# A change to a kernel

A Trainium2 kernel in Tile. Each change is traced through the code before it is run; then its result is given, and at the end why.

## The inputs

From the reference program:

~~~python
D_MODEL = 1024
BATCH = 1
SEQ = 512
DEPTH = 2
GRID_W = 64
NA_HEADS = 16
NA_HEAD_DIM = D_MODEL // NA_HEADS
NA_WIN_H = 8
NA_WIN_W = 16
MLA_HEADS = 16
MLA_Q_LORA = D_MODEL // 4
MLA_KV_LORA = D_MODEL // 8
MLA_NOPE = 64
MLA_ROPE = 32
MLA_V = 64
ROPE_THETA = 10000.0
Q_BLOCK = 128
FFN_DIM = 2816
N_EXPERTS = 8
TOP_K = 2
EXPERT_DIM = 1792
NORM_EPS = 1e-6
kernel_name = "hybrid_na_mla_moe_adaln_encoder"
_drawn_inputs = setup_inputs
def setup_inputs(seed: int = 0) -> dict:
    key = jax.random.key(seed)
    ks = iter(jax.random.split(key, 32))
    n_even = (DEPTH + 1) // 2
    n_odd = DEPTH // 2
    D = D_MODEL
    def nrm(shape, fan_in, mult=1.0):
        return jax.random.normal(next(ks), shape, jnp.float32) * (mult * fan_in ** -0.5)
    return {
        "x": jax.random.normal(next(ks), (BATCH, SEQ, D), jnp.float32),
        "c": jax.random.normal(next(ks), (BATCH, D), jnp.float32),
        "w_ada": nrm((DEPTH, D, 6 * D), D, 0.5),
        "b_ada": 0.02 * jax.random.normal(next(ks), (DEPTH, 6 * D), jnp.float32),
        "na_w_qkv": nrm((n_even, D, 3 * D), D),
        "na_rpb": 0.1 * jax.random.normal(next(ks), (n_even, NA_HEADS, 2 * NA_WIN_H - 1, 2 * NA_WIN_W - 1), jnp.float32),
        "na_w_o": nrm((n_even, D, D), D),
        "ffn_w_gu": nrm((n_even, D, 2 * FFN_DIM), D),
        "ffn_w_down": nrm((n_even, FFN_DIM, D), FFN_DIM),
        "mla_w_down": nrm((n_odd, D, MLA_Q_LORA + MLA_KV_LORA + MLA_ROPE), D),
        "mla_q_norm": 1.0 + 0.01 * jax.random.normal(next(ks), (n_odd, MLA_Q_LORA), jnp.float32),
        "mla_w_uq": nrm((n_odd, MLA_Q_LORA, MLA_HEADS * (MLA_NOPE + MLA_ROPE)), MLA_Q_LORA),
        "mla_kv_norm": 1.0 + 0.01 * jax.random.normal(next(ks), (n_odd, MLA_KV_LORA), jnp.float32),
        "mla_w_ukv": nrm((n_odd, MLA_KV_LORA, MLA_HEADS * (MLA_NOPE + MLA_V)), MLA_KV_LORA),
        "mla_w_o": nrm((n_odd, MLA_HEADS * MLA_V, D), MLA_HEADS * MLA_V),
        "moe_w_router": nrm((n_odd, D, N_EXPERTS), D),
        "moe_w_gu": nrm((n_odd, N_EXPERTS, D, 2 * EXPERT_DIM), D),
        "moe_w_down": nrm((n_odd, N_EXPERTS, EXPERT_DIM, D), EXPERT_DIM),
        "final_norm": 1.0 + 0.01 * jax.random.normal(next(ks), (D,), jnp.float32),
    }
def setup_inputs(seed=0):
    import zlib
    import numpy as np
    out = dict(_drawn_inputs(seed))
    spreads = {}
    factors = {'na_rpb': 5.34, 'mla_q_norm': 8.0, 'mla_kv_norm': 8.0, 'final_norm': 5.825}
    for name, (base, spread) in spreads.items():
        noise = np.random.default_rng([zlib.crc32(name.encode()), seed]).standard_normal(out[name].shape)
        drawn = base * np.exp(spread * noise) if base else spread * noise
        out[name] = __import__('jax').numpy.asarray(drawn.astype(out[name].dtype))
    for name, factor in factors.items():
        out[name] = (out[name] * factor).astype(out[name].dtype)
    return out
~~~

## The kernel

This version passes the check below. Parts that the changes do not touch are left out, as marked.

~~~python
from contextlib import ExitStack
import numpy as np
import concourse.bass as bass
import concourse.tile as tile
from concourse import mybir
from concourse.masks import make_identity
F32 = mybir.dt.float32
F32R = mybir.dt.float32r
I32 = mybir.dt.int32
AF = mybir.ActivationFunctionType
OP = mybir.AluOpType
AX = mybir.AxisListType
ET = mybir.EngineType
PSUM = bass.MemoryType.PSUM
DRAM = bass.MemoryType.DRAM
P = 128
S = 512
D = 1024
KD = D // P
NH = 16
HD = 64
FF = 2816
NE = 8
ED = 1792
CAP = 256
EPS = 1e-6
# ... lines 27 to 38 left out
MANUAL = True
AHEAD = 2
N_FIRST = 2
NKT = 3
MLA_POOL = 2
NQB = 4
FEW = 64
BG = 1, 2, 1, 0, 1, 1
NORM_A, NORM_B = 2, 5
NORM_AT = 4, 6
ALL = slice(0, S)
# ... lines 50 to 55 stand in the diff
        self.dbg = dbg
        pool = lambda name, bufs, **kw: ctx.enter_context(tc.tile_pool(name=name, bufs=bufs, **kw))
        self.consts = pool("consts", 1)
        self.big = pool("big", 3)
        self.rawp = pool("raw", N_RAW)
        self.splitp = pool("split", N_SPLIT)
        self.dram = pool("dram", 1, space=DRAM)
        self.Y = self.dram.tile([(NE - 1) * CAP, D], F32, name="Y")
        self.jobs = []
        self.done = {}
        self.emitted = 0
# ... lines 67 to 71 left out
        self.piece = self.pool_every = 0
    def add_slots(self, pool, n, big, raw_pool, n_raw):
        self.extra = pool
        self.slots = ["split"] * N_SPLIT + ["extra"] * n + ["big"] * big
# ... lines 76 to 79 left out
    def add_split(self, key, srcs, nk, cols, perm=None):
        self.jobs.append(("split", key, srcs, nk, cols, perm))
# ... lines 82 to 84 left out
    def need(self, key, ahead=1):
        while key not in self.done:
            self.emit()
        idx = self.done[key][2]
        n, extra = idx + 1, 0
# ... lines 90 to 96 left out
    def emit(self):
# ... lines 98 to 104 left out
        else:
            _, key, srcs, nk, cols, perm = job
            hi, lo = self.emit_split(srcs, nk, cols, perm, raw=self.loaded.pop(i, None))
            self.done[key] = (hi, lo, i)
    def preload(self, n, limit=None):
        for i in range(self.emitted + len(self.loaded), min(self.emitted + n, limit or len(self.jobs))):
            if self.jobs[i][0] == "adac":
                self.loaded[i] = self.load_ada_cols(*self.jobs[i][1])
            else:
                _, _, srcs, nk, _, _ = self.jobs[i]
                self.loaded[i] = self.load_raw(srcs, nk)
    def raw_tile(self, shape):
        n = int(np.prod(shape[1:]))
# ... lines 118 to 123 left out
        if len(shape) == 3:
            v = v.rearrange("p (a b) -> p a b", a=shape[1])
        return v
    def split_tiles(self, shape, pool=None):
        n = int(np.prod(shape[1:]))
# ... lines 129 to 132 left out
        if kind == "big":
            both = [self.big_split[:, i, 0:n] for i in range(2)]
# ... lines 135 to 137 left out
        return [v.rearrange("p (a b) -> p a b", a=shape[1]) for v in both]
    def load_raw(self, srcs, nk):
        raw = self.raw_tile([P, nk, sum(s.shape[-1] for _, s in srcs)])
        for c0, src in srcs:
            if len(src.shape) == 3:
# ... lines 143 to 145 left out
            self.nc.sync.dma_start(raw[:, :, c0:c0 + src.shape[2]], src)
        return raw
    def emit_split(self, srcs, nk, cols, perm=None, pool=None, raw=None):
# ... lines 149 to 151 left out
        w = raw.shape[-1]
        hi, lo = self.split_tiles([P, nk, cols], pool)
# ... lines 154 to 156 left out
        for _ in self.pieces(hi, lo, raw):
            pass
        return hi, lo
    def pieces(self, hi, lo, raw, early=0):
        nc = self.nc
        step = max(1, 1024 // raw.shape[-1])
        parts = [slice(a, min(raw.shape[1], a + step)) for a in range(0, raw.shape[1], step)]
        if early:
            for c in parts:
                nc.scalar.copy(hi[:, c], raw[:, c])
            yield
        for c in parts:
            if not early:
                nc.scalar.copy(hi[:, c], raw[:, c])
            self.piece += 1
            eng = nc.gpsimd if self.pool_every and self.piece % self.pool_every == 0 else nc.vector
            eng.tensor_tensor(lo[:, c], raw[:, c], hi[:, c].bitcast(F32), op=OP.subtract)
        yield
    def split_steps(self, job, raw):
        _, key, _, nk, cols, _ = job
        hi, lo = self.split_tiles([P, nk, cols])
        self.done[key] = (hi, lo, self.emitted)
        return self.pieces(hi, lo, raw, 1)
    def split_piece(self, hi, lo, src):
        self.nc.scalar.copy(hi, src)
        self.nc.vector.tensor_sub(lo, src, hi.bitcast(F32))
    def emit_ada(self, layer, which, j):
        nc = self.nc
        raw = self.raw_tile([P, 2, D])
        src = self.d["w_ada"][layer, :, which * D:(which + 1) * D].rearrange("(p j) n -> p j n", p=P)
        nc.sync.dma_start(raw, src[:, 2 * j:2 * j + 2, :])
        if j == 0:
            self.ada_acc = self.accp.tile([P, D], F32, name="ada_acc")
        acc = self.ada_acc
        for i in range(2):
# ... lines 192 to 194 left out
            else:
                nc.vector.scalar_tensor_tensor(acc, raw[:, i], c, acc, op0=OP.mult, op1=OP.add)
# ... lines 197 to 201 left out
    def ada_finish(self, acc, layer, which, m0, n):
        nc = self.nc
        for a in range(0, n, 4):
# ... lines 205 to 209 left out
            nc.vector.tensor_reduce(t[:, 0:c], ps[:, 0:c], axis=AX.X, op=OP.add)
            self.ada_add(t[:, 0:c], layer, which, m0 + a)
    def load_ada_cols(self, layer, which, b):
        raw = self.raw_tile([P, KD, 256])
        c0 = which * D + b * 256
        self.nc.sync.dma_start(raw, self.d["w_ada"][layer, :, c0:c0 + 256].rearrange("(p j) n -> p j n", p=P))
# ... lines 216 to 220 left out
        ps = self.mm.tile([P, S], F32, name="ada_ps", tag="mm")
# ... lines 222 to 227 left out
    def ada_columns(self):
        nc = self.nc
        for row, layer, which, b in self.ada_rows:
            ps = self.mm.tile([P, S], F32, name="ada_ps", tag="mm")
            for m in range(2):
                nc.tensor.matmul(ps[:, m:m + 1], row[:, m * P:(m + 1) * P], self.ones[:, 0:1], start=True, stop=True)
            self.ada_add(ps[:, 0:2], layer, which, 2 * b)
        self.ada_rows = []
    def ada_add(self, sums, layer, which, m0):
        c0 = (layer * 6 + which) * KD + m0
        col = self.mod[:, c0:c0 + sums.shape[1]]
        self.nc.vector.scalar_tensor_tensor(col, sums, 1.0 if which in (1, 4) else 0.0, col, op0=OP.add, op1=OP.add)
# ... lines 240 to 242 left out
    def proj(self, hi, lo, m, act_hi, act_lo, nk, cols=P, tok=ALL):
        ps = self.mm.tile([P, S], F32, name="mm", tag="mm")
        for k in range(nk):
            self.step(ps[0:cols], hi, lo, m * P, act_hi, act_lo, k, nk, tok)
        return ps
    def step(self, ps, hi, lo, c0, act_hi, act_lo, k, nk, tok=ALL):
        c = slice(c0, c0 + ps.shape[0])
        self.passes(ps[:, tok], hi[:, k, c], lo[:, k, c], act_hi[k][:, tok], act_lo[k][:, tok], k == 0, k == nk - 1)
    def passes(self, ps, ah, al, bh, bl, first, last):
        nc = self.nc
        nc.tensor.matmul(ps, ah, bh, start=first, stop=False)
        nc.tensor.matmul(ps, ah, bl, start=False, stop=False)
        nc.tensor.matmul(ps, al, bh, start=False, stop=last)
# ... lines 256 to 267 left out
        ps = self.mm.tile([P, S], F32, name="st_ps", tag="mm")
# ... lines 269 to 303 left out
        yield from self.rstd_steps([(acc, D)], eng=nc.vector)
# ... lines 305 to 322 left out
    def residual(self, xT, m, ps, layer, which, tok=ALL):
# ... lines 324 to 346 left out
        for _ in steps:
# ... lines 348 to 355 left out
    def setup(self):
# ... lines 357 to 366 left out
        self.ones = c.tile([P, P], F32, name="ones")
# ... lines 368 to 371 left out
        ps = self.mm.tile([P, S], F32, name="b_ps", tag="mm")
        nc.tensor.transpose(ps[:, 0:96], brow, self.ident[0:96, 0:96])
        nc.vector.tensor_copy(self.mod, ps[:, 0:96])
    def plan(self):
# ... lines 376 to 399 left out
        for g, (f0, f1) in enumerate(self.ffn_groups()):
            for f in range(f0, f1, 2):
                for t in range(2):
                    c0 = t * FF + f * P
# ... lines 404 to 409 left out
        wm = d["mla_w_down"][0]
# ... lines 411 to 445 left out
        if self.dbg is not None and name in self.d:
            self.nc.sync.dma_start(self.d[name], t)
    def na_phase(self):
        nc, tc, d = self.nc, self.tc, self.d
        with ExitStack() as es:
# ... lines 451 to 453 left out
            st = pool("na_static", 1)
# ... lines 455 to 483 left out
            with tc.manual_schedule(), tc.tile_pool(name="na_first", bufs=1, space=PSUM) as ps_f:
# ... lines 485 to 493 left out
                sums = self.x_stats(xT, self.new_big("squares"))
# ... lines 495 to 529 left out
            w2 = pool("na_w2", 2)
# ... lines 531 to 661 left out
    def ffn_phase(self, xT, hH, hL, norm):
        nc, tc = self.nc, self.tc
        with ExitStack() as es:
            pool = lambda name, bufs, **kw: es.enter_context(tc.tile_pool(name=name, bufs=bufs, **kw))
            ap = pool("ffn_a", 10)
            w2 = pool("ffn_w2", 2)
# ... lines 668 to 715 left out
    def mla_phase(self, xT, hH, hL, norm):
        nc, tc, d = self.nc, self.tc, self.d
        scale = 96.0 ** -0.5
        with ExitStack() as es:
            pool = lambda name, bufs, **kw: es.enter_context(tc.tile_pool(name=name, bufs=bufs, **kw))
            st = self.mlap = pool("mla_static", 1)
            w2 = pool("mla_w2", 2)
# ... lines 723 to 738 left out
            def latent(psums, tok):
                accs = [(a, n * P) for a, n in zip(sq, (2, 1))]
                parts = [(0, cq, 0), (0, cq, 1), (1, ckv, 0)]
# ... lines 742 to 764 left out
            XT = self.dram.tile([P, KD, S], F32, name="X2T")
# ... lines 766 to 856 left out
    def moe_plan(self):
        d = self.d
        for e in range(NE):
            wgu, wd = d["moe_w_gu"][0, e], d["moe_w_down"][0, e]
            for j in range(7):
                for t in range(2):
                    rows = wgu[t * 512:(t + 1) * 512]
# ... lines 864 to 868 left out
    def router(self, small, hp, ps_a, ps_b, ps_c, cst):
# ... lines 870 to 927 left out
        def rest(R, C, T, idx0, ps_y):
# ... lines 929 to 948 left out
            V.tensor_tensor(pw, pw, bc(mx, 2, 8), op=OP.mult)
            def chosen(name, val):
                out = small(name, 8)
                V.tensor_tensor(prod, sab, val, op=OP.mult)
                V.tensor_reduce(out, prod.rearrange("p c i e -> p (c i) e"), axis=AX.X, op=OP.add)
# ... lines 954 to 957 left out
            dest, wm, near = small("dest", 8, dt=I32), small("wm", 8), small("near", 8)
            q, r, col = small("q", 8), small("r", 8), small("col", 8)
            V.tensor_scalar(q, place, 128.0, None, op0=OP.is_ge)
            for lim in (256.0, 384.0):
                V.scalar_tensor_tensor(q, place, lim, q, op0=OP.is_ge, op1=OP.add)
            V.scalar_tensor_tensor(r, q, -128.0, place, op0=OP.mult, op1=OP.add)
            V.scalar_tensor_tensor(col, ce, 4.0, q, op0=OP.mult, op1=OP.add)
            yield
            ps = ps_y.tile([P, S], F32, name="y", tag="y")
            for t in range(4):
                nc.tensor.matmul(ps[:, 0:1], onehot[:, t].bitcast(F32), tokid[:, t:t + 1], start=t == 0, stop=t == 3)
            V.tensor_scalar(idx0[:, 1:2], ps[:, 0:1], -1.0, 0.0, op0=OP.add, op1=OP.max)
            yield
            R, C = (x.rearrange("p (n c) -> p n c", n=8) for x in (R, C))
            W = T[:, 256:272].rearrange("p (n c) -> p n c", n=8)
            here = iota[:, 4 * (NE - 1):4 * (NE - 1) + 2]
            for n in range(8):
                nc.gpsimd.tensor_scalar(R[:, n], iota, r[:, n:n + 1], None, op0=OP.is_equal)
                nc.gpsimd.tensor_scalar(C[:, n], iota[:, 0:32], col[:, n:n + 1], tokid[:, n % 4:n % 4 + 1], op0=OP.is_equal, op1=OP.mult)
                nc.gpsimd.tensor_scalar(W[:, n], here, col[:, n:n + 1], w[:, n:n + 1], op0=OP.is_equal, op1=OP.mult)
            yield
            ps = ps_y.tile([P, S], F32, name="y", tag="y")
            for n in range(8):
                nc.tensor.matmul(ps[:, 0:32], R[:, n].bitcast(F32), C[:, n].bitcast(F32), start=n == 0, stop=n == 7)
            for n in range(8):
                nc.tensor.matmul(ps[:, 32:34], R[:, n].bitcast(F32), W[:, n], start=n == 0, stop=n == 7)
            tab, idx, w_row = small("tab", 32), small("idx", 32, dt=I32), small("w_row", 2)
            V.tensor_scalar(tab, ps[:, 0:32], -1.0, None, op0=OP.add)
            V.tensor_scalar(idx, tab, 0.0, None, op0=OP.max)
            V.tensor_copy(w_row, ps[:, 32:34])
            yield
            V.scalar_tensor_tensor(wm, place, float(CAP), w, op0=OP.is_lt, op1=OP.mult)
            V.scalar_tensor_tensor(wm, ce, NE - 1.0, wm, op0=OP.is_lt, op1=OP.mult)
            V.tensor_scalar(near, place, CAP - 1.0, None, op0=OP.min)
            V.scalar_tensor_tensor(near, ce, float(CAP), near, op0=OP.mult, op1=OP.add)
            V.tensor_scalar(dest, near, (NE - 1.0) * CAP - 1.0, None, op0=OP.min)
            self.rt = dict(idx=idx, tab=tab, dest=dest, wm=wm, w=w, r=r, col=col, w_row=w_row)
            yield
        return logits, first_rows, rest
    def moe_phase(self, xT, oH, oL):
        nc, tc, d = self.nc, self.tc, self.d
        with ExitStack() as es:
            pool = lambda name, bufs, **kw: es.enter_context(tc.tile_pool(name=name, bufs=bufs, **kw))
            early = pool("moe_early", 1, side="right")
            HT = self.dram.tile([S, D], F32, name="HT")
            XT = self.dram.tile([S, D], F32, name="XT")
            self.GF = self.dram.tile([1, D], F32, name="GF")
            Y = self.Y
            cst = early.tile([P, 204], F32, name="cst")
            nc.scalar.dma_start(cst, d["moe_const"][:, P:])
            small = lambda name, *shape, dt=F32: early.tile([P, *shape], dt, name=name)
            idx0, cnt = small("idx0", 2, dt=I32), small("cnt", 9, dt=I32)
            with ExitStack() as hs:
# ... lines 1011 to 1014 left out
                h_tok = hp.tile([P, 4, D], F32, name="h_tok")
                onehot = hp.tile([P, 4, P], F32, name="onehot")
                gf = hp.tile([1, D], F32, name="gf")
                nc.scalar.dma_start(gf, d["b_ada"][1:2, 5 * D:6 * D])
                logits, first_rows, rest = self.router(small, hp, *(ps_r.tile([P, S], F32, name=n) for n in ("ra", "rb", "rc")), cst)
# ... lines 1020 to 1035 left out
                for _ in norm(HALVES[1]):
                    pass
                first_rows(onehot, idx0, cnt)
# ... lines 1039 to 1041 left out
                for h in range(2):
                    ps = self.mm.tile([P, S], F32, name="ada_ps", tag="mm")
                    nc.tensor.matmul(ps, self.ones, self.ada_acc[:, h * S:(h + 1) * S], start=True, stop=True)
# ... lines 1045 to 1048 left out
            st = pool("moe_static", 1)
            w1 = pool("moe_w1", 1)
            w2 = pool("moe_w2", 2)
            ps_gu = pool("moe_gu", 2, space=PSUM)
            ps_y = pool("moe_y", 2, space=PSUM)
            ps_t = pool("moe_t", 1, space=PSUM)
            ps_1 = pool("moe_1", 1, space=PSUM)
            second = [ps_1.tile([P, S], F32, name=f"second{i}") for i in range(2)]
# ... lines 1057 to 1060 left out
            A = st.tile([P, 14, 512], F32R, name="a")
            xb1 = st.tile([P, D], F32, name="xb1")
            act1 = st.tile([P, 256], F32, name="act1")
            up1 = st.tile([FEW, 256], F32, name="up1")
            he_all, self.big_split = (self.big.tile([P, *n], F32R, name=w, tag="big") for w, n in (("he", (KD, 512)), ("hilo", (2, 2048))))
            self.big_raw = self.big.tile([P, 2, 2048], F32, name="raws", tag="big")
            x_tok = self.big_raw.rearrange("p a (b c) -> p (a b) c", b=2)
            def gather(out, table, i, column):
                nc.gpsimd.indirect_dma_start(out=out, out_offset=None, in_=table,
                                             in_offset=bass.IndirectOffsetOnAxis(ap=i[:, column:column + 1], axis=0))
            def rows_tile():
                return w1.tile([P, D], F32, name="xb")
# ... lines 1073 to 1079 left out
            def store_part(x, ks, b, ps, n=P):
                src = ps[:, 0:(ks.stop - ks.start) * n].rearrange("p (k t) -> p k t", t=n)
                self.split_piece(part(x, ks, b, 0, n), part(x, ks, b, 1, n), src)
            def rows0(he, t, h, b=0, ps=None):
# ... lines 1084 to 1086 left out
                store_part(he, slice(4 * h, 4 * h + 4), b, ps)
            def rows1(he, spare):
                for h, ps in enumerate((tp1, spare)):
                    turn_rows(ps, xb1, h)
                    store_part(he, slice(4 * h, 4 * h + 4), 1, ps)
            def rows1_few(he, spare):
                for h, ps in enumerate((tp1, spare)):
                    for k in range(4):
                        c = (4 * h + k) * P
                        nc.tensor.transpose(ps[:, k * FEW:(k + 1) * FEW], xb1[0:FEW, c:c + P], self.ident[0:FEW, 0:FEW])
                    store_part(he, slice(4 * h, 4 * h + 4), 1, ps, FEW)
            def passes(ps, xh, xl, wh, wl, first, last):
                nc.tensor.matmul(ps, xh, wh, start=first, stop=False)
                nc.tensor.matmul(ps, xh, wl, start=False, stop=False)
                nc.tensor.matmul(ps, xl, wh, start=False, stop=last)
# ... lines 1102 to 1111 left out
            def store_turn(A, j, b, ps):
                store_part(A, slice(2 * j, 2 * j + 2), b, ps)
            def down(ps, A, b, i, w, cols=ALL):
                out = ps[:, cols]
                for k in range(4 * i, min(14, 4 * i + 4)):
                    x = [part(A, k, b, z) for z in range(2)]
                    passes(out, x[0], x[1], w[0][:, k - 4 * i, cols], w[1][:, k - 4 * i, cols], k == 0, k == 13)
            def out_rows(e, n, b, ps):
                yo = w2.tile([P, S], F32, name="yo")
                nc.scalar.copy(yo, ps)
                r0 = e * CAP + b * P
                nc.gpsimd.dma_start(Y[r0:r0 + P, n * S:(n + 1) * S], yo)
            def act_tile():
                return w2.tile([P, 256], F32, name="act0")
# ... lines 1126 to 1129 left out
            def few_swiglu(ps):
                a = act1[0:FEW]
                for c, t in enumerate((a, up1)):
                    nc.scalar.copy(t, ps[FEW:P, c * 256:(c + 1) * 256])
                for c, t in enumerate((a, up1)):
# ... lines 1135 to 1137 left out
            def few_turn():
                for i in range(2):
                    nc.tensor.transpose(tp1[:, i * FEW:(i + 1) * FEW], act1[0:FEW, i * P:(i + 1) * P], self.ident[0:FEW, 0:FEW])
            def few_store(A, j):
                store_part(A, slice(2 * j, 2 * j + 2), 1, tp1, FEW)
            def few_out(e, n, ps):
                gs = w2.tile([P, S], F32, name="yo")[0:FEW]
                nc.scalar.copy(gs, ps[FEW:P])
                nc.vector.tensor_add(gs, ps[0:FEW], gs)
                r0 = e * CAP + P
# ... lines 1148 to 1156 stand in the diff
                    R = act1[:, 0:P]
                    for n in range(8):
                        nc.vector.tensor_scalar(R, iota, self.rt["r"][:, n:n + 1], None, op0=OP.is_equal)
                        nc.vector.tensor_scalar(C, iota[:, 0:32], self.rt["col"][:, n:n + 1], self.rt["w"][:, n:n + 1], op0=OP.is_equal, op1=OP.mult)
                        nc.tensor.matmul(ps[:, 0:32], R, C, start=n == 0, stop=n == 7)
                    nc.vector.tensor_copy(tab2[0][:, 1], far(ps[:, 0:32]))
                    nc.vector.tensor_copy(tab2[1], tab2[0])
                    cur = tab2[0]
                    io = op.tile([P, 2], I32, name="io")
                    oh = self.big_split[:, 0, 0:2 * S].rearrange("p (b t) -> p b t", b=2)
                    with tc.For_i(0, NE, 1) as e:
                        ew = lambda name: d[name][0, bass.ds(e, 1)]
                        nc.vector.tensor_scalar(io, cur[:, 0, 0], 0.0, None, op0=OP.max)
                        he = he_all
                        for b in range(2):
                            t = rows_tile()
                            gather(t, HT, io, b)
                            for i in range(4):
                                nc.vector.tensor_scalar(oh[:, b, i * P:(i + 1) * P], iota, float(i * P), cur[:, 0, 0, b:b + 1], op0=OP.add, op1=OP.is_equal)
                            for h in range(2):
                                rows0(he, t, h, b)
                        for j in range(7):
                            pss = [ps_gu.tile([P, S], F32, name="gu", tag="gu") for _ in range(2)]
                            for t in range(2):
                                rows = ew("moe_w_gu")[:, t * 512:(t + 1) * 512]
                                w = self.emit_split([(h * 256, rows[:, :, h * ED + j * 256:h * ED + (j + 1) * 256]) for h in range(2)],
# ... lines 1183 to 1185 left out
                            for b in range(2):
# ... lines 1187 to 1190 left out
                                store_turn(A, j, b, ps)
                        for n in range(2):
                            pss = [ps_y.tile([P, S], F32, name="y", tag="y") for _ in range(2)]
                            for i in range(4):
                                k0, k1 = 4 * i, min(14, 4 * i + 4)
                                w = self.emit_split([(0, ew("moe_w_down")[:, k0 * P:k1 * P, n * S:(n + 1) * S])], k1 - k0, 512, pool=self.extra)
                                for b in range(2):
                                    down(pss[b], A, b, i, w)
                            yo = []
                            for b in range(2):
                                t = w2.tile([P, S], F32, name="yo")
                                nc.vector.tensor_scalar_mul(t, pss[b], cur[:, 1, 0, b:b + 1])
                                yo.append(t)
                            for i in range(4):
                                ps = ps_gu.tile([P, S], F32, name="gu", tag="gu")
                                for b in range(2):
                                    nc.tensor.matmul(ps, oh[:, b, i * P:(i + 1) * P].bitcast(F32), yo[b], start=b == 0, stop=b == 1)
                                t = rows_tile()
                                nc.vector.tensor_mul(t[:, 0:S], ps, gf_row[:, n * S:(n + 1) * S])
                                xs = x_tok[:, i, n * S:(n + 1) * S]
# ... lines 1211 to 1219 stand in the diff
                with tc.If(n > P):
                    if few is None:
                        many()
                    else:
                        with tc.If(n > P + FEW) as wide:
                            many()
                        with wide.Else():
                            few()
            def second_rows(n, he, few_too, spare):
                second_block(n, lambda: rows1(he, spare), (lambda: rows1_few(he, spare)) if few_too else None)
            steps = [(e, s) for e in range(NE) for s in range(11)]
# ... lines 1231 to 1244 left out
            xb0 = rows_tile()
            gather(xb0, HT, idx0, 0)
            scratch = A[:, 10:13].rearrange("p a b -> p (a b)")
            tail = rest(scratch[:, 0:1024], scratch[:, 1024:1280], w2.tile([P, S], F32, name="yo"), idx0, ps_y)
            next(tail)
            for i in range(4):
                for h in range(2):
                    ps = ps_gu.tile([P, S], F32, name="gu", tag="gu")
                    turned(ps, xT, i, h)
                    nc.scalar.copy(x_tok[:, i, h * S:(h + 1) * S], ps)
            next(tail)
            with tc.If(n_next > P):
                gather(xb1, HT, idx0, 1)
            next(tail)
            he_next = he_all
            rows0(he_next, xb0, 0)
# ... lines 1261 to 1276 stand in the diff
                n, g = divmod(s - 7, 2)
                ws = [self.done[k][0:2] for k in step_jobs(i)]
                if s == 0:
                    n_reg, he = n_next, he_next
                    act0 = None
                if s == (3 if e == 0 else 1) and e < last:
                    n_next = count(e + 1)
                    xb0 = rows_tile()
                    gather(xb0, HT, idx, 4 * (e + 1))
                    with tc.If(n_next > P):
                        gather(xb1, HT, idx, 4 * (e + 1) + 1)
                owe = lambda *f: pend.append(f)
                if s < 7 or g == 0:
                    second.reverse()
                    ps1 = second[0]
                parts = [ALL] if e < last or s < 9 else HALVES if s == 9 else HALVES[0:1]
                if s < 7:
                    ps = ps_gu.tile([P, S], F32, name="gu", tag="gu")
                    for t in range(2):
                        gate_up(ps, he, 0, t, ws[t])
                    flush()
                    pend_reg, pend_few = n_reg, e < last
                    prev, act0 = act0, act_tile()
# ... lines 1300 to 1310 stand in the diff
                    ps = ps_t.tile([P, S], F32, name="tp", tag="tp")
                    turn(prev, ps)
                    store_turn(A, s - 1, 0, ps)
                    owe(lambda A=A, j=s - 1: store_turn(A, j, 1, tp1), lambda A=A, j=s - 1: few_store(A, j))
                if s < 7:
                    owe(lambda ps=ps1: swiglu(act1, ps), lambda ps=ps1: few_swiglu(ps))
                def many():
                    for t in range(2):
                        if s < 7:
                            gate_up(ps1, he, 1, t, ws[t])
                    if s >= 7:
                        for ps, cols in zip(second, parts):
                            for t in range(2):
                                down(ps, A, 1, 2 * g + t, ws[t], cols)
                    if prev is not None:
                        turn(act1, tp1)
                def few():
                    for t in range(2):
                        if s < 7:
                            few_rows(ps1, he, ws[t], 4 * t, 4 * t + 4, KD)
                        else:
                            k0 = 8 * g + 4 * t
                            few_rows(ps1, A, ws[t], k0, min(14, k0 + 4), 14)
                    if prev is not None:
                        few_turn()
                if i == 0:
                    second_rows(n_reg, he, True, second[1])
                second_block(n_reg, many, few if e < last else None)
                if s >= 7 and g == 1 and e < last:
                    out_rows(e, n, 0, py)
# ... lines 1341 to 1390 stand in the diff
                    if s in (7, 8):
                        rows0(he_next, xb0, s - 7, ps=ps_gu.tile([P, S], F32, name="gu", tag="gu"))
                    if s == 9:
                        second_rows(n_next, he_next, e + 1 < last, second[1])
                emit_to(2 * i + POST)
                if i == 0:
                    for t in range(4):
                        nc.scalar.dma_start(XT[t * P:(t + 1) * P], x_tok[:, t])
                if 1 <= i < 3:
                    next(tail)
                if i == 2:
# ... lines 1402 to 1441 stand in the diff
        k.plan()
        with ExitStack() as mm:
            k.mm_stack = mm
            k.mm = mm.enter_context(tc.tile_pool(name="mm", bufs=3, space=PSUM))
            k.accp = mm.enter_context(tc.tile_pool(name="acc", bufs=1))
            k.stat = mm.enter_context(tc.tile_pool(name="stat", bufs=1))
            k.stat2 = mm.enter_context(tc.tile_pool(name="stat2", bufs=3))
            state = k.na_phase()
            if dbg == "na":
                return
# ... lines 1452 to 1464 left out
def na_masks():
# ... lines 1466 to 1469 left out
    for v, b in enumerate((0, 1, 3)):
# ... lines 1471 to 1476 left out
def rope_table():
# ... lines 1478 to 1483 left out
    scale = 96.0 ** -0.5
    return np.concatenate([cos, sin, -scale * cos, -scale * sin], 0).astype(np.float32)
# ... lines 1486 to 1506 left out
def kernel(**inputs):
# ... lines 1508 to 1511 left out
    for name, a in host_inputs(inputs).items():
        arrays[f"in_{name}_dram"] = a
        aps[name] = nc.dram_tensor(f"in_{name}_dram", a.shape, mybir.dt.from_np(a.dtype), kind="ExternalInput").ap()
    aps["out"] = nc.dram_tensor("out_0_dram", (S, D), F32, kind="ExternalOutput").ap()
# ... lines 1516 to 1522 left out
~~~

## The check

Each version is built for the chip and then run in the instruction-level simulator with its race detector on. The run must end, and the outputs must be finite and agree with the reference within bounds. A version can fail by a data race, a semaphore race, a deadlock, NaN or inf, wrong values, a read of memory that it has not written, or a refusal by the build. The simulator fills memory that was never written with NaN and refuses most reads of bytes that still belong to an earlier tile. Tile gives a tile its slot at its first write; tiles of one tag take their slots in the order in which the code first writes them, while other ready work may be reordered; a deadlock over slots is found when the kernel is built.

## Change 1, to the kernel above

~~~diff
--- before.py
+++ after.py
@@ -50,6 +50,8 @@
 HALVES = slice(0, S // 2), slice(S // 2, S)
 PRE, POST = 4, 6
 PIECES = slice(0, S), slice(S, S + 256), slice(S + 256, D)
+ADDS = {2: (0, 1), 3: (2, 3), 4: (4, 5), 5: (6,), 6: (7,)}
+FETCH = {1: (0, 1), 2: (2, 3), 3: (4, 5), 4: (6,), 5: (7,)}
 class Kernel:
     def __init__(self, ctx, tc, d, dbg=None):
         self.ctx, self.tc, self.nc, self.d = ctx, tc, tc.nc, d
@@ -1148,9 +1150,13 @@
                 nc.gpsimd.dma_start(Y[r0:r0 + FEW, n * S:(n + 1) * S], gs)
             def overflow():
                 iota, tokid = cst[:, 0:128], cst[:, 128:132]
+                for b in range(2):
+                    to_tokens(XT, xr, b)
+                for t in range(4):
+                    nc.scalar.dma_start(x_tok[:, t], XT[t * P:(t + 1) * P])
                 with tc.tile_pool(name="over", bufs=1, side="right") as op:
-                    C = op.tile([P, 32], F32, name="C")
-                    tab2 = [op.tile([P, 2, NE, 2], F32, name=f"tab2{i}") for i in range(2)]
+                    C = xb1[:, 0:32]
+                    tab2 = [xb1[:, 32 * i:32 * i + 32].rearrange("p (z e q) -> p z e q", z=2, e=NE) for i in (1, 2)]
                     far = lambda t: t.rearrange("p (e q) -> p e q", q=4)[:, :, 2:4]
                     nc.vector.tensor_copy(tab2[0][:, 0], far(self.rt["tab"]))
                     ps = ps_t.tile([P, S], F32, name="tp", tag="tp")
@@ -1211,9 +1217,8 @@
                                 nc.vector.tensor_add(xs, xs, t[:, 0:S])
                         nc.vector.tensor_copy(cur[:, :, 0:NE - 1], tab2[1][:, :, 1:NE])
                         nc.vector.tensor_copy(tab2[1], cur)
-                for i in range(4):
-                    for n in range(3):
-                        self.square_sum(x_tok, w2, ssq, n, i)
+                token_sums()
+                tokens_out()
             def count(e):
                 return nc.values_load(cnt[0:1, e:e + 1], engines=[ET.PE, ET.Activation, ET.DVE, ET.Pool, ET.SP], min_val=0, max_val=S)
             def second_block(n, many, few):
@@ -1261,16 +1266,54 @@
             rows0(he_next, xb0, 1, ps=ps_y.tile([P, S], F32, name="y", tag="y"))
             pend = []
             pend_reg, pend_few = None, False
-            ssq = st.tile([P, 6, 4], F32, name="ssq")
+            ssq, rss = st.tile([P, 6, 4], F32, name="ssq"), st.tile([P, 2, 6], F32, name="rss")
+            spot = st.tile([P, 2], I32, name="spot")
             def flush():
                 if pend:
                     second_block(pend_reg, lambda: [f[0]() for f in pend], (lambda: [f[1]() for f in pend]) if pend_few else None)
                     pend.clear()
-            def weigh(cols, ps, b=0):
-                for b, p in enumerate(ps, b):
-                    t = w2.tile([P, S], F32, name="yo")[:, cols]
-                    nc.vector.scalar_tensor_tensor(t, p[:, cols], self.rt["w_row"][:, b:b + 1], gf_row[:, n * S:(n + 1) * S][:, cols], op0=OP.mult, op1=OP.mult)
-                    self.split_piece(yl[:, n, b, 0, cols], yl[:, n, b, 1, cols], t)
+            def rstd_of(sums, v, y, z):
+                nc.vector.scalar_tensor_tensor(v, sums[0], EPS, sums[1], op0=OP.add, op1=OP.add)
+                for x in sums[2:]:
+                    nc.vector.tensor_add(v, v, x)
+                nc.scalar.activation(z, v, AF.Sqrt)
+                nc.vector.reciprocal(y, z)
+                nc.vector.scalar_tensor_tensor(z, y, -0.5, y, op0=OP.mult, op1=OP.mult)
+                nc.vector.tensor_mul(z, z, v)
+                nc.vector.scalar_tensor_tensor(y, z, 1.5, y, op0=OP.add, op1=OP.mult)
+            def square_sum(x, out):
+                t = w2.tile([P, S], F32, name="yo")[:, 0:x.shape[-1]]
+                nc.scalar.activation(t, x, AF.Square, scale=D ** -0.5, accum_out=out)
+            def token_sums():
+                for t in range(4):
+                    for h in range(2):
+                        square_sum(x_tok[:, t, h * S:(h + 1) * S], ssq[:, h, t:t + 1])
+            def tokens_out():
+                y = ssq[:, 3]
+                rstd_of([ssq[:, 0], ssq[:, 1]], ssq[:, 2], y, ssq[:, 4])
+                for t in range(4):
+                    out = read[t % 2]
+                    nc.vector.scalar_tensor_tensor(out, x_tok[:, t], y[:, t:t + 1], fn_row, op0=OP.mult, op1=OP.mult)
+                    nc.sync.dma_start(d["out"][t * P:(t + 1) * P], out)
+            def to_tokens(table, rows, b):
+                nc.gpsimd.indirect_dma_start(out=table, out_offset=bass.IndirectOffsetOnAxis(ap=spot[:, b:b + 1], axis=0),
+                                             in_=rows[:, b], in_offset=None, bounds_check=S - 1, oob_is_err=False)
+            def rows_add(b, ps, cols, c0, n=0):
+                c = slice(c0 + cols.start, c0 + cols.stop)
+                t = w2.tile([P, S], F32, name="yo")[:, cols]
+                nc.vector.scalar_tensor_tensor(t, ps[:, cols], self.rt["w_row"][:, b:b + 1], gf_row[:, c], op0=OP.mult, op1=OP.mult)
+                nc.vector.tensor_add(xr[:, b, c], xr[:, b, c], t)
+                square_sum(xr[:, b, c], rss[:, b, n:n + 1])
+            def rows_out(b):
+                rstd_of([rss[:, b, n:n + 1] for n in range(2 + b)], *(rss[:, b, n:n + 1] for n in range(3, 6)))
+                y = rss[:, b, 4:5]
+                if b:
+                    nc.scalar.mul(xg[:, 1, 0:S], xg[:, 1, 0:S], y)
+                    nc.vector.scalar_tensor_tensor(xg[:, 1, PIECES[2]], xr[:, 1, PIECES[2]], y, fn_row[:, PIECES[2]], op0=OP.mult, op1=OP.mult)
+                    nc.vector.tensor_scalar_mul(xg[:, 1, PIECES[1]], xg[:, 1, PIECES[1]], y)
+                else:
+                    nc.scalar.mul(xg[:, 0], xg[:, 0], y)
+                to_tokens(d["out"], xg, b)
             last = NE - 1
             for i, (e, s) in enumerate(steps):
                 emit_to(2 * i + PRE)
@@ -1300,11 +1343,9 @@
                     swiglu(act0, ps)
                 else:
                     if g == 0:
-                        pys = [ps_y.tile([P, S], F32, name="y", tag="y") for _ in parts]
-                        py = pys[0]
-                    for b, cols in enumerate(parts):
-                        for t in range(2):
-                            down(pys[b], A, 0, 2 * g + t, ws[t], cols)
+                        py = ps_y.tile([P, S], F32, name="y", tag="y")
+                    for t in range(2):
+                        down(py, A, 0, 2 * g + t, ws[t])
                     flush()
                     prev = act0 if s == 7 else None
                 if prev is not None:
@@ -1341,50 +1382,57 @@
                     owe(lambda e=e, n=n, ps=ps1: out_rows(e, n, 1, ps), lambda e=e, n=n, ps=ps1: few_out(e, n, ps))
                 if e == last:
                     if s == 0:
+                        n_max = nc.values_load(cnt[0:1, 8:9], min_val=0, max_val=S)
                         turns.close()
                         late = pool("moe_late", 1)
                         self.raw_slots = [self.rawp]
                         gf_row = late.tile([P, D], F32, name="gf_row")
                         fn_row = late.tile([P, D], F32, name="fn_row")
+                        xr, xg = (late.tile([P, 2, D], F32, name=n) for n in ("xr", "xg"))
                         x_tok = self.big_raw.rearrange("p a (b c) -> p (a b) c", b=2)
                         nc.scalar.dma_start(gf_row, self.GF.broadcast_to([P, D]))
                         nc.scalar.dma_start(fn_row, d["final_norm"].rearrange("(o n) -> o n", o=1).broadcast_to([P, D]))
                         for t in range(4):
                             nc.scalar.dma_start(x_tok[:, t], XT[t * P:(t + 1) * P])
-                        oh = rows_tile().rearrange("p (b t) -> p b t", b=2).bitcast(F32R)
-                        for b in range(2):
-                            for c in range(4):
-                                nc.vector.tensor_scalar(oh[:, b, c * P:(c + 1) * P], cst[:, 0:128], float(c * P),
-                                                        tab[:, 4 * last + b:4 * last + b + 1], op0=OP.add, op1=OP.is_equal)
+                        read = [xb1, rows_tile()]
+                        tab_e = tab[:, 4 * last:4 * last + 2]
+                        nc.vector.tensor_scalar(spot, tab_e, 0.0, 2.0 * S, op0=OP.is_lt, op1=OP.mult)
+                        nc.vector.tensor_tensor(spot, spot, tab_e, op=OP.add)
                     if s == 5:
                         self.turn_no %= len(self.slots)
                         self.slots.remove("big")
-                    if 1 < s <= 9:
-                        c = s - 2
-                        xs = x_tok[:, c % 4]
-                        nc.vector.scalar_tensor_tensor(xb1, xb1, wm[:, c:c + 1], gf_row, op0=OP.mult, op1=OP.mult)
-                        nc.vector.tensor_add(xs, xs, xb1)
-                    if 1 <= s < 9:
-                        gather(xb1, Y, dest, s - 1)
+                    for c in ADDS.get(s, ()):
+                        xs, r = x_tok[:, c % 4], read[c % 2]
+                        nc.vector.scalar_tensor_tensor(r, r, wm[:, c:c + 1], gf_row, op0=OP.mult, op1=OP.mult)
+                        nc.gpsimd.tensor_tensor(xs, xs, r, op=OP.add)
+                        if c >= 4:
+                            nc.scalar.dma_start(XT[c % 4 * P:(c % 4 + 1) * P], xs)
+                    for c in FETCH.get(s, ()):
+                        gather(read[c % 2], Y, dest, c)
+                    if s == 7:
+                        for b in range(2):
+                            gather(xr[:, b], XT, idx, 4 * last + b)
+                        nc.scalar.activation(ssq[:, 5, 0:1], self.ones[:, 0:1], AF.Sqrt)
+                        token_sums()
                     if s == 8:
-                        yl = self.big_split.rearrange("p a (b c d) -> p a b c d", b=2, c=2)
-                        nc.scalar.activation(ssq[:, 5, 0:1], self.ones[:, 0:1], AF.Sqrt)
-                    if s == 8:
-                        weigh(ALL, (py, ps1))
+                        rows_add(0, py, ALL, 0)
+                        rows_add(1, ps1, ALL, 0)
+                        for b in range(2):
+                            nc.gpsimd.tensor_tensor(xg[:, b, 0:S], xr[:, b, 0:S], fn_row[:, 0:S], op=OP.mult)
                     if s == 9:
-                        self.last_rows(0, ALL, oh, yl, x_tok, ps_gu, w2, ssq)
+                        tokens_out()
                     if s == 10:
-                        weigh(HALVES[0], (py, ps1))
-                        cols = HALVES[1]
-                        for t in range(2):
-                            down(pys[1], A, 0, 2 * g + t, ws[t], cols)
-                        weigh(cols, pys[1:])
-                        self.last_rows(1, HALVES[0], oh, yl, x_tok, ps_gu, w2, ssq)
+                        rows_add(0, py, ALL, S, 1)
+                        nc.vector.tensor_mul(xg[:, 0, S:D], xr[:, 0, S:D], fn_row[:, S:D])
+                        rows_out(0)
+                        rows_add(1, second[0], HALVES[0], S, 1)
+                        c = PIECES[1]
+                        nc.vector.tensor_mul(xg[:, 1, c], xr[:, 1, c], fn_row[:, c])
                         with tc.If(n_reg > P):
                             for t in range(2):
-                                down(second[1], A, 1, 2 * g + t, ws[t], cols)
-                        weigh(cols, second[1:], 1)
-                        self.last_rows(2, cols, oh, yl, x_tok, ps_gu, w2, ssq)
+                                down(second[1], A, 1, 2 * g + t, ws[t], HALVES[1])
+                        rows_add(1, second[1], HALVES[1], S, 2)
+                        rows_out(1)
                 if s >= 7 and e < last:
                     if s == 7:
                         he_next = he_all
@@ -1402,40 +1450,8 @@
                     idx, dest, wm, tab = (self.rt[n] for n in ("idx", "dest", "wm", "tab"))
             flush()
             order.close()
-            n_max = nc.values_load(cnt[0:1, 8:9], min_val=0, max_val=S)
-            v, y, z = (ssq[:, a] for a in range(3, 6))
-            def final_rstd():
-                nc.vector.scalar_tensor_tensor(v, ssq[:, 0], EPS, ssq[:, 1], op0=OP.add, op1=OP.add)
-                nc.vector.tensor_add(v, v, ssq[:, 2])
-                nc.scalar.activation(z, v, AF.Sqrt)
-                nc.vector.reciprocal(y, z)
-                nc.vector.scalar_tensor_tensor(z, y, -0.5, y, op0=OP.mult, op1=OP.mult)
-                nc.vector.tensor_mul(z, z, v)
-                nc.vector.scalar_tensor_tensor(y, z, 1.5, y, op0=OP.add, op1=OP.mult)
-            with tc.If(n_max > CAP) as many_rows:
+            with tc.If(n_max > CAP):
                 overflow()
-                final_rstd()
-            with many_rows.Else():
-                final_rstd()
-            for i in range(4):
-                for h in range(2):
-                    c = slice(h * S, (h + 1) * S)
-                    nc.vector.scalar_tensor_tensor(x_tok[:, i, c], x_tok[:, i, c], y[:, i:i + 1], fn_row[:, c], op0=OP.mult, op1=OP.mult)
-                    (nc.sync if h else nc.scalar).dma_start(d["out"][i * P:(i + 1) * P, c], x_tok[:, i, c])
-    def last_rows(self, piece, cols, oh, yl, x_tok, ps_gu, w2, ssq):
-        nc = self.nc
-        for i in range(4):
-            ps = ps_gu.tile([P, S], F32, name="gu", tag="gu")[:, cols]
-            for b in range(2):
-                for z in range(2):
-                    nc.tensor.matmul(ps, oh[:, b, i * P:(i + 1) * P], yl[:, piece > 0, b, z, cols], start=b == 0 and z == 0, stop=b == 1 and z == 1)
-            xs = x_tok[:, i, PIECES[piece]]
-            nc.vector.tensor_add(xs, xs, ps)
-            self.square_sum(x_tok, w2, ssq, piece, i)
-    def square_sum(self, x_tok, w2, ssq, n, i):
-        cols = PIECES[n]
-        t = w2.tile([P, S], F32, name="yo")[:, 0:cols.stop - cols.start]
-        self.nc.scalar.activation(t, x_tok[:, i, cols], AF.Square, scale=D ** -0.5, accum_out=ssq[:, n, i:i + 1])
 def hybrid_kernel(tc, d, dbg=None):
     with ExitStack() as ctx:
         k = Kernel(ctx, tc, d, dbg)
~~~

### Trace

1. Hunks in order.
   - Constants ADDS and FETCH appear, with columns 0 to 7 of `dest`/`wm`.
   - `overflow` opens with `to_tokens(XT, xr, b)` and a reload of `x_tok`; `C` and `tab2` move from pool `over` into `xb1`.
   - The end of `overflow` becomes `token_sums()` and `tokens_out()`.
   - `rss` [P,2,6] and `spot` [P,2] I32 join `moe_static`; helpers `rstd_of`, `square_sum`, `token_sums`, `tokens_out`, `to_tokens`, `rows_add` and `rows_out` are defined.
   - `pys` shrinks to one `py`, tag "y".
   - In the last expert, `xr`, `xg` and `read = [xb1, rows_tile()]` appear; the one-hot `oh` goes, fetches use two buffers, XT is written back, and out is written by a plain store and a scatter.
   - The tail after `order.close()` shrinks to `tc.If(n_max > CAP)` with `overflow()`. The methods `last_rows` and `square_sum` go.

2. ADDS and FETCH. At s=1, columns 0 and 1 are fetched into read[0] and read[1]. At s=2 ADDS consumes 0 and 1, then FETCH takes 2 and 3. At s=4 it consumes 4 and 5 and fetches 6; at s=5 it consumes 6 and fetches 7; at s=6 it consumes 7. Each column meets its parity buffer, and each fetch follows the add that frees it. Y rows of expert 6 owed at its s=10 are written by `flush()` in step (7,0), before the first fetch. This closes.

3. XT write-back. Columns 4 to 7 add the second choice to `x_tok[:, 0..3]`, then `nc.scalar.dma_start(XT[...], xs)` stores. Block 3 is stored at s=6; `gather(xr[:, b], XT, idx, ...)` comes at s=7. XT is a `self.dram` tile, so Tile orders store and gather through its tracking. `idx` is max(tab, 0), within 0..511. The adds on GpSimd have only SBUF operands: legal.

4. `spot`. For an empty row tab is -1: the first instruction gives 1024, the second 1023, above `bounds_check=S - 1` = 511, and `oob_is_err=False` drops the row. For a token 37 it gives 0+37. Both are exact in fp32, being below 2^24. This closes.

5. `rss` columns. `rows_out(0)` sums columns 0 and 1, written at s=8 (n=0) and s=10 (n=1). `rows_out(1)` sums 0, 1 and 2, with pieces S, 256 and 256 wide covering 1024. v, y and z take columns 3, 4 and 5. The slices into `xg[:, 1]` are 0:512, 512:768 and 768:1024, each written before `rows_out(1)` scatters it. Consistent.

6. PSUM. `py` is one [P,S] bank per n, written by `down(py, A, 0, ...)` at s=7..10. At s=10 `parts` is only HALVES[0], and the second half of block 1 goes to `second[1]` under the If, read with HALVES[1]; it is the same arrangement of columns as the replaced lines. When n_reg is at most P the bank holds older finite sums, and dropped rows hide them. No open fault.

7. The output. `tokens_out()` at s=9 stores all of `d["out"]` on SP; the scatters at s=10 rewrite the rows of the last expert. The Trainium skill's DMA page says that two DMAs are ordered only by a completion wait. Tile must supply that wait from the overlap on `d["out"]`. It generates the semaphores from access history, and nothing printed switches that off for this tensor.

8. Lifetimes of `read`. `rows_tile()` is `w1.tile([P, D], F32, name="xb")`, and `w1 = pool("moe_w1", 1)`: a single slot under tag "xb". At (7,0) `read[1]` is such a tile; its first write is the s=1 gather of column 1. The earlier holder, `xb0` of expert 7, was last read by `rows0(he_next, xb0, ...)` at (6,8), so the slot is free. Between s=0 and s=10 of the last expert no other `rows_tile()` is called, as the xb0 branch requires `e < last`. `tokens_out()` at s=9 uses read[0] and read[1] twice each. Fine so far.

9. Is `read[1]` used again after a newer "xb" tile? Follow `overflow()`, which is traced whenever the kernel is built, since `tc.If` is a run-time branch. Inside the loop, `t = rows_tile()` with `gather(t, HT, io, b)`: b=0 gives a new tile X1, b=1 gives X2; later `t = rows_tile()` with `tensor_mul(t[:, 0:S], ps, ...)` gives more, eight per iteration (two n, four i). Each needs the one slot. After the loop comes `tokens_out()`: `out = read[t % 2]`, and for t=1 and t=3 it writes `read[1]` and stores it with `nc.sync.dma_start`. `read` is the same list from (7,0); no line in `overflow` rebinds it.

10. Slot order. The release of the tile `read[1]` depends on all of its accessors, the t=1 and t=3 instructions at the end of `overflow` included. X1's first write, the gather in the loop, needs that release. Those accessors read `x_tok`, which the loop updates (`nc.vector.tensor_add(xs, xs, t[:, 0:S])`), so they need the loop, which needs X1. The ring is: X1 waits for the slot of `read[1]`; `read[1]` waits for `tokens_out` in `overflow`; `tokens_out` waits for `x_tok` from the loop; the loop waits for X1. Could reordering open it? The accessors follow the loop in data, so no order works. Could a second slot exist? The pool's count is 1 and the tag is the name.

11. Did the old tail avoid this? The old (7,0) `rows_tile()` held `oh`, last read by `last_rows` at s=10, and `overflow` made its own `oh` from `big_split`; the slot was free when the loop came. The new `tokens_out` call inside `overflow` is what stretches the lifetime.

12. Other places in `overflow`. `C` and `tab2` in `xb1` use columns 0 to 95, and `xb1` is a `moe_static` tile that is not rotated; `tokens_out` overwrites it after the loop. `to_tokens(XT, xr, b)` restores the finished unnormalised rows before the reload. Operands are legal.

13. Weighing. The out ordering in step 7 rests on Tile's tracking and only concerns run time. The ring in step 10 involves a one-slot tag, is independent of input, and is met when the kernel is built, since the overflow body is scheduled whether or not it runs. The forecast is a deadlock over the "xb" slot between `rows_tile()` in the overflow loop and `read[1]` in the following `tokens_out()`.

Verdict before the run: it deadlocks (chance of passing: 8 in 100).

### Result

The version deadlocked.

~~~text
DeadlockException: Deadlock detected!
Tile xb_17683 (needed by I-17670, BassTileLoopBlock from kernel.py::1173) is waiting for a slot of tag 'xb' (without tag= or offset=, a tile's tag is its name) of pool 'moe_w1' (bufs=1); all of that tag's slots are held by xb_16724.
If the tiles on a line above must be live at the same time, raise bufs= for their tag or give some of them another tag.
  line 1532, in kernel: with tile.TileContext(nc) as tc:
~~~

## Trying a fix

Step 10 found it: `xb_17683`, needed by loop block I-17670, is a `rows_tile()` of the overflow loop, and the one `moe_w1` slot is held by `xb_16724`, evidently `read[1]`. `tokens_out()` must take its second buffer anew at each use; `read` then ends at s=6.

~~~diff
--- before.py
+++ after.py
@@ -1293,5 +1293,5 @@
                 rstd_of([ssq[:, 0], ssq[:, 1]], ssq[:, 2], y, ssq[:, 4])
                 for t in range(4):
-                    out = read[t % 2]
+                    out = rows_tile() if t % 2 else xb1
                     nc.vector.scalar_tensor_tensor(out, x_tok[:, t], y[:, t:t + 1], fn_row, op0=OP.mult, op1=OP.mult)
                     nc.sync.dma_start(d["out"][t * P:(t + 1) * P], out)
~~~

The tile `read[1]` is last used by the add at s=6, so the loop finds its slot free. Each odd block of `tokens_out()` takes a new "xb" tile, whose predecessor ends in an earlier store or in the loop, so no ring remains. No space is added. The remaining risk is a fault that the deadlock hid: the ordering of the scatters into `out`, the indirect bounds, or values in the reworked last expert. Chance of passing: 77 in 100.

The patched version passed the check.

The pass confirms that no slot ring is left, so the patch cures the fault; it was not run on a chip. It gives up nothing: block 3 waited for block 1's store before too. The forecast's "ends in an earlier store or in the loop" misses one case: at s=9 the predecessor of block 1's tile is `read[1]`, which ends in the add at s=6. Whether the run entered `overflow()` is not shown.

## Why change 1 failed

The rule is that a tile's release depends on all of its accessors, and a one-slot tag gives its slot on only after that release. The first half is the language's release rule; the message shows the second.

Before the change the tile that `rows_tile()` gave in the last expert was last read by `last_rows` at s=10, ahead of `overflow()`, whose loop could then take the slot.

On a chip. The build stops while the instructions are being ordered, so no program exists and nothing reaches a chip.

The trace in hindsight. The forecast was right, by the right cause. Steps 9 and 10 decided it: they followed `read[1]` past the loop's `rows_tile()` calls and closed the ring through `x_tok`.

Recounted: eight later tiles per iteration (two n, four i) plus two gather tiles is right; so are 1024-1=1023 against the bound 511, and 512+256+256=1024.

Step 6 leaned on old finite contents of the two `second` banks, and step 7 on Tile's ordering of the store and scatter to `d["out"]`; the failing build settled neither. The patched version passed with that ordering left to Tile, which answers step 7 for the simulator. It answers step 6 only if the last expert drew at most P rows in that run, which is not shown. Step 11's account of the old tail agrees with the printed removals.

To carry over. When a change uses a tile of a one-slot tag again after code, such as a loop, that takes a new tile of the same tag, check whether the late use needs the results of that code; if so, the old tile and that code block each other.
